# A change to a kernel

A Trainium2 kernel in Tile for eight cores. Each change is traced through the code before it is run; then its result is given, and at the end why.

## The inputs

From the reference program:

~~~python
D_MODEL = 1024
BATCH = 1
SEQ = 512
DEPTH = 1
CHUNK = 64
N_MEM = 256
RWKV_WIDTH = D_MODEL // 2
RWKV_HEAD = 64
RWKV_HEADS = RWKV_WIDTH // RWKV_HEAD
LORA_W = 32
LORA_A = 32
LORA_G = 96
LNX_EPS = 64e-5
SWA_WIDTH = D_MODEL - RWKV_WIDTH
SWA_HEAD = 64
SWA_Q_HEADS = SWA_WIDTH // SWA_HEAD
SWA_KV_HEADS = 2
SWA_REP = SWA_Q_HEADS // SWA_KV_HEADS
WINDOW = 128
WIN_CHUNKS = WINDOW // CHUNK
WIN = WIN_CHUNKS * CHUNK
N_BUCKETS = 32
MAX_DISTANCE = 128
MEM_HEADS = 4
MEM_HEAD = D_MODEL // MEM_HEADS
N_KEYS = 128
N_EXPERTS = N_KEYS * N_KEYS
PEER_HEADS = 8
PEER_TOPK = 16
PEER_DKEY = 256
PEER_HALF = PEER_DKEY // 2
PEER_BLOCK = 128
RMS_EPS = 1e-6
NEG_INF = -1e30
RWKV_SPLITS = (RWKV_WIDTH, RWKV_WIDTH, RWKV_WIDTH, LORA_W, LORA_A, LORA_G)
RWKV_COLS = sum(RWKV_SPLITS)
SWA_Q_COLS = SWA_Q_HEADS * SWA_HEAD
SWA_KV_COLS = SWA_KV_HEADS * SWA_HEAD
SWA_COLS = SWA_Q_COLS + 2 * SWA_KV_COLS
IN_COLS = RWKV_COLS + SWA_COLS
~~~

## The kernel

This version passes the check below. Parts that the changes do not touch are left out, as marked.

~~~python
import math
import ml_dtypes
import numpy as np
import concourse.bass as bass
from concourse import mybir
from concourse.kernels.custom_comms.mesh import (
    tile_mesh_allgather_device,
    tile_mesh_alltoall_device,
    tile_mesh_reducescatter_device,
)
DT = mybir.dt
BF, F, FR, I32 = DT.bfloat16, DT.float32, DT.float32r, DT.int32
OP = mybir.AluOpType
AF = mybir.ActivationFunctionType
AX = mybir.AxisListType
RG = [list(range(8))]
CORES = ("core_a", "core_b", "hbm")
CW = math.exp(-0.5)
BLOCKS = [(0, 1, 16), (1, 1, 8), (2, 2, 5), (4, 4, 3), (8, 8, 1)]
NC_ = sum(na * nb for _, na, nb in BLOCKS)
def input_shard_spec():
    c = CORES
    return {
        "w0": (None, c), "a0": (None, c), "k_k": (None, c), "k_a": (None, c),
        "lnx_w": (None, c), "lnx_b": (None, c), "r_k": (None, c, None),
        "w_up": (None, None, c), "a_up": (None, None, c), "g_up": (None, None, c),
        "sinks": (None, c), "rel_bias": (None, c),
        "expert_u": (None, c, None), "expert_v": (None, c, None),
    }
def _bucket(rel):
    half, max_exact = 16, 8
    n = abs(rel)
    if n < max_exact:
        b = n
    else:
        nf = np.float32(max(n, 1))
        v = np.log(nf / np.float32(max_exact)) / np.float32(math.log(128 / max_exact))
        b = min(max_exact + int(np.float32(v * np.float32(half - max_exact))), half - 1)
    return (half if rel > 0 else 0) + b
def _consts():
    i = np.arange(128)
    p, q = i[:, None], i[None, :]
    cols, off = [], {}
    def add(name, a):
        off[name] = (sum(c.shape[1] for c in cols), a.shape[1])
        cols.append(np.asarray(a, np.float32))
    add("mS", p < q)
    add("mI", p <= q)
    add("l1", (p == q + 1) & (p % 2 == 1))
    add("l1T", (q == p + 1) & (q % 2 == 1))
    for n in (2, 4, 8, 16, 32, 64):
        add(f"lv{n}", (p // n == q // n + 1) & ((p // n) % 2 == 1))
    add("iota", np.broadcast_to(q, (128, 128)))
    add("BD", p // 64 == q // 64)
    add("iota16", np.broadcast_to(np.arange(16)[None], (128, 16)))
    add("scan", np.broadcast_to((np.arange(256) % 128 != 0)[None], (128, 256)))
    add("J", p + q == 127)
# ... lines 58 to 75 left out
    add("pos", np.broadcast_to(pos, (128, NC_)))
    return np.concatenate(cols, 1), off
def kernel(tc, ins, outs, dbg=None):
    nc = tc.nc
    V, S, G, T, SY = nc.vector, nc.scalar, nc.gpsimd, nc.tensor, nc.sync
    def left(name):
        return tc.alloc_tile_pool(name=name, bufs=1, side="left", reuse_waits="tile")
    def right(name):
        return tc.alloc_tile_pool(name=name, bufs=1, side="right", reuse_waits="tile")
    def dump(name, ap):
        if dbg and name in dbg:
            SY.dma_start(out=dbg[name], in_=ap)
    pidS = SY.partition_id()
    PA = left("PA")
    PU = left("PU")
    PW = left("PW")
    R1 = right("R1")
    PP = tc.alloc_tile_pool(name="PP", bufs=1, space=bass.MemoryType.PSUM)
    def ps(shape, dt=F):
        return PP.tile(shape, dt, name="ps", tag="ps", bufs=4)
    def pb(shape, dt=F):
        return PP.tile(shape, dt, name="bg", tag="bg", bufs=2)
    def pc_(shape, dt=F):
        return PP.tile(shape, dt, name="cg", tag="cg", bufs=2)
    def pa(shape, dt, name):
        return PA.tile(shape, dt, name=name)
    def r1(shape, dt, name, tag=None, bufs=1):
        if tag is None:
            return R1.tile(shape, dt, name=name)
        return R1.tile(shape, dt, name=name, tag=tag, bufs=bufs)
    mhalf = pa([128, 8], F, "mhalf")
    G.memset(mhalf[:], -0.5)
    onesF = pa([128, 128], F, "onesF")
    V.memset(onesF[:], 1.0)
    onesR = pa([128, 128], FR, "onesR")
    V.tensor_copy(onesR[:], onesF[:])
    cblob, coff = _consts()
    ncol = cblob.shape[1]
    iddram = nc.inline_tensor(np.eye(128, dtype=ml_dtypes.bfloat16), name="kident")
    cdram = nc.inline_tensor(cblob.astype(ml_dtypes.bfloat16), name="kconst")
    idt = pa([128, 128], BF, "idt")
    SY.dma_start(out=idt[:], in_=iddram[:, :])
    identB = idt[:]
    x = ins["x"][0].rearrange("(n p) d -> n p d", p=128)
    xt = [PW.tile([128, 1024], BF, name=f"xt{n}", tag=f"Q{n}") for n in range(4)]
    for n in range(4):
        SY.dma_start(out=xt[n][:], in_=x[n])
    pstA = r1([32, 128], BF, "pstA")
    pstB = r1([7, 128], BF, "pstB")
    pstM = r1([4, 128], BF, "pstM")
    pstF = r1([8, 128], BF, "pstF")
    def put(eng, dst, row, lo, ap, n):
        f = ap.shape[0]
        src = ap.rearrange("(o f) -> o f", o=1).unsqueeze(1).to_broadcast([1, n, f])
        eng.dma_start(out=dst[row:row + 1, lo:lo + n * f].rearrange("o (h f) -> o h f", h=n), in_=src)
    mu = ins["mu_shift"][0]
    pidG = G.partition_id()
    put(G, pstM, 2, 0, mu[1600:1696], 1)
    put(G, pstM, 2, 96, mu[1536:1568], 1)
    put(G, pstM, 3, 0, mu[1568:1600], 4)
    put(G, pstM, 0, 0, mu[bass.ds(pidG * 64, 64)], 1)
    put(G, pstM, 0, 64, mu[bass.ds(pidG * 64 + 512, 64)], 1)
    put(G, pstM, 1, 0, mu[bass.ds(pidG * 64 + 1024, 64)], 2)
    lup = r1([128, 2, 64], BF, "lup")
    SY.dma_start(out=pstA[0:8, :], in_=ins["g_mix"][0].rearrange("(k p) -> k p", p=128))
    wst = PW.tile([128, 8, 544], BF, name="wst", tag="Qw")
    win = ins["w_in"][0]
    wi = win.rearrange("(k p) n -> p k n", p=128)
    SY.dma_start(out=wst[:, :, 0:160], in_=wi[:, :, 1536:1696])
    for j in (1, 0, 2):
        SY.dma_start(out=wst[:, :, 160 + 64 * j:224 + 64 * j], in_=wi[:, :, bass.ds(pidS * 64 + 512 * j, 64)])
    SY.dma_start(out=wst[:, :, 352:416], in_=wi[:, :, bass.ds(pidS * 64 + 1696, 64)])
    for j in range(2):
        SY.dma_start(out=wst[:, :, 416 + 64 * j:480 + 64 * j], in_=wi[:, :, bass.ds((pidS // 4) * 64 + 2208 + 128 * j, 64)])
    relb = r1([32, 1], BF, "relb")
    SY.dma_start(out=relb[:], in_=ins["rel_bias"][:, :])
    snk = r1([128, 1], BF, "snk")
    SY.dma_start(out=snk[:], in_=ins["sinks"][0:1, 0:1].to_broadcast([128, 1]))
    cst = pa([128, ncol], BF, "cst")
    SY.dma_start(out=cst[:], in_=cdram[:, :])
    for j, nm in enumerate(["g_mem", "g_memkv", "g_ffn"]):
        SY.dma_start(out=pstA[8 * j + 8:8 * j + 16, :], in_=ins[nm][0].rearrange("(k p) -> k p", p=128))
    SY.dma_start(out=pstF[:], in_=ins["g_final"].rearrange("(k p) -> k p", p=128))
    def C(name, lo=0, hi=None):
        o, w = coff[name]
        return cst[:, o + lo:o + (w if hi is None else hi)]
    identF = pa([128, 128], F, "identF")
    sq = r1([128, 1024], BF, "sq")
    ss = pa([128, 8], F, "ss")
    rs = pa([128, 8], F, "rs")
    bst = r1([128, 2, 2, 6], F, "bst")
    bmv = r1([128, 2, 2], F, "bmv")
    dgh = r1([128, 4, 128], BF, "dgh", "t2")
    dgl = r1([128, 4, 128], BF, "dgl", "t3")
    gmix = pa([128, 8], F, "gmix")
    wr = PW.tile([128, 8, 544], FR, name="wr", tag="A2")
    hT = PW.tile([128, 8, 512], FR, name="hT", tag="A1")
    prm = pa([128, 12], F, "prm")
    omu = pa([128, 4], F, "omu")
    hw = pa([128, 2], F, "hw")
    oka = pa([128, 1], F, "oka")
    gns = pa([128, 32], F, "gns")
    lupr = r1([128, 2, 64], FR, "lupr")
    def PR(i):
        return prm[:, i:i + 1]
    def gv(j):
        return gns[:, 8 * j:8 * j + 8]
    def bcast_rows(cols, n, alloc, eng=None):
        pbr = alloc([128, n * 128])
        for j in range(n):
            dg = r1([128, 128], FR, "dg", "dg", 3)
            (eng or V).tensor_scalar(dg[:], identF[:], cols[:, j:j + 1], None, OP.mult)
            T.matmul(pbr[:, j * 128:(j + 1) * 128], onesR[:], dg[:], start=True, stop=True)
        return pbr
    def wscale(eng, dst, src, w):
        g3 = gmix[:].unsqueeze(2).to_broadcast([128, 8, w])
        eng.tensor_tensor(wr[:, :, dst:dst + w], wst[:, :, src:src + w], g3, OP.mult)
    def proj(lo, hi, alloc):
        p = alloc([hi - lo, 512])
        for k in range(8):
            T.matmul(p[:], wr[:, k, lo:hi], hT[:, k, :], start=(k == 0), stop=(k == 7))
        return p
    def keep(p, muc, name, tag):
        a = r1([128, 512], F, name, tag)
        S.activation(a[:], p[:], AF.Copy, scale=omu[:, muc:muc + 1])
        return a
    def shift_stacked(p, a, b, muc, name):
        o = r1([128, 256], F, name)
        pr = slice(b, b + 64)
        G.tensor_copy(o[0:64, 0:1], a[pr, 0:1])
        V.scalar_tensor_tensor(o[0:64, 1:256], p[pr, 0:255], PR(7 + muc)[pr], a[pr, 1:256], OP.mult, OP.add)
        V.scalar_tensor_tensor(o[64:128, :], p[pr, 255:511], PR(7 + muc)[pr], a[pr, 256:512], OP.mult, OP.add)
        return o
    def st(name, dt=F, tag=None):
        return r1([128, 256], dt, name, tag)
    def c2(ap):
        return ap.rearrange("p (c t) -> p c t", c=2)
    ET = mybir.EngineType
    with tc.manual_schedule(engines={ET.PE, ET.Activation, ET.DVE, ET.Pool}):
        V.tensor_copy(identF[:], identB)
        pwm = pb([128, 512])
        for j in range(20):
            T.matmul(pwm[:, 128 * (j % 4):128 * (j % 4) + 128], identB, identB, start=True, stop=True)
        def cols(c):
            G.tensor_tensor(rs[:, c], rs[:, c], mhalf[:, 0:2], OP.pow)
        for n in (0, 2, 3):
            S.activation(sq[:], xt[n][:], AF.Square, accum_out=ss[:, n:n + 1])
        for h in range(2):
            V.bn_stats(bst[:, 0, h, :], xt[1][:, h * 512:h * 512 + 512])
        V.bn_aggr(bmv[:, 0, :], bst[:, 0])
        V.tensor_scalar(bmv[:, 0, 1:2], bmv[:, 0, 1:2], 1e-6, None, OP.add)
        V.scalar_tensor_tensor(rs[:, 1:2], bmv[:, 0, 0:1], bmv[:, 0, 0:1], bmv[:, 0, 1:2], OP.mult, OP.add)
        V.tensor_scalar(rs[:, 0:1], ss[:, 0:1], 1.0 / 1024, 1e-6, OP.mult, OP.add)
        cols(slice(0, 2))
        for n in (2, 3):
            V.tensor_scalar(rs[:, n:n + 1], ss[:, n:n + 1], 1.0 / 1024, 1e-6, OP.mult, OP.add)
        cols(slice(2, 4))
        for row, nm in enumerate(("w0", "a0", "k_k", "k_a")):
            put(G, pstB, row, 0, ins[nm][0], 2)
        put(G, pstB, 4, 0, ins["r_k"][0, 0], 2)
        put(G, pstB, 5, 0, ins["lnx_w"][0], 2)
        put(G, pstB, 6, 0, ins["lnx_b"][0], 2)
        G.dma_start(out=lup[96:128, 0, :], in_=ins["w_up"][0])
        G.dma_start(out=lup[0:32, 0, :], in_=ins["a_up"][0])
        G.dma_start(out=lup[0:96, 1, :], in_=ins["g_up"][0])
        pa_ = pc_([128, 8], BF)
        T.transpose(pa_[:], pstA[0:8, :], identB[0:8, 0:8])
        V.tensor_copy(gmix[:], pa_[:])
        for j in range(56):
            T.matmul(pwm[:, 128 * (j % 4):128 * (j % 4) + 128], identB, identB, start=True, stop=True)
        for n in range(4):
            V.tensor_scalar(dgh[:, n, :], identB, rs[:, n:n + 1], None, OP.mult)
            V.scalar_tensor_tensor(dgl[:, n, :], identF[:], rs[:, n:n + 1], dgh[:, n, :], OP.mult, OP.subtract)
        wscale(G, 512, 32, 32)
        wscale(G, 256, 288, 64)
        for k in range(8):
            pt = ps([128, 512])
            for n in range(4):
                T.matmul(pt[:, n * 128:(n + 1) * 128], xt[n][:, k * 128:(k + 1) * 128], dgh[:, n, :], start=True, stop=False)
                T.matmul(pt[:, n * 128:(n + 1) * 128], xt[n][:, k * 128:(k + 1) * 128], dgl[:, n, :], start=False, stop=True)
            if k in (0, 2, 3, 4, 6):
                S.copy(hT[:, k, :], pt[:])
            else:
                V.tensor_copy(hT[:, k, :], pt[:])
            if k == 0:
                wscale(V, 0, 64, 96)
                wscale(V, 96, 0, 32)
            if k == 2:
                wscale(V, 128, 160, 128)
        G.tensor_copy(lupr[96:128, 0, :], lup[96:128, 0, :])
        G.tensor_copy(lupr[0:32, 0, :], lup[0:32, 0, :])
        G.tensor_copy(lupr[0:96, 1, :], lup[0:96, 1, :])
        wscale(G, 320, 480, 64)
        wscale(G, 384, 352, 128)
        pp_ = pc_([128, 12], BF)
        T.transpose(pp_[:, 8:12], pstM[:], identB[:4, :4])
        V.tensor_copy(prm[:, 7:11], pp_[:, 8:12])
        V.tensor_scalar(omu[:], prm[:, 7:11], -1.0, 1.0, OP.mult, OP.add)
        pp2_ = pc_([128, 8], BF)
        T.transpose(pp2_[:, 0:7], pstB[:], identB[:7, :7])
        V.tensor_copy(prm[:, 0:7], pp2_[:, 0:7])
        V.tensor_scalar(hw[:], prm[:, 0:2], 0.5, None, OP.mult)
        V.tensor_scalar(oka[:], PR(3), -1.0, 1.0, OP.mult, OP.add)
        pg = proj(0, 128, ps)
        gw = r1([128, 512], F, "gw", "t2")
        lor = r1([128, 512], FR, "lor", "t4")
        sg = r1([96, 512], F, "sg", "t5")
        S.activation(gw[:], pg[:], AF.Copy, scale=omu[:, 2:3])
        V.scalar_tensor_tensor(gw[:, 1:512], pg[:, 0:511], PR(9), gw[:, 1:512], OP.mult, OP.add)
        S.activation(lor[96:128, :], gw[96:128, :], AF.Tanh)
        prk = proj(128, 256, ps)
        ark = keep(prk, 0, "ark", "t0")
        S.activation(sg[:], gw[0:96, :], AF.Tanh, scale=0.5)
        k_ = shift_stacked(prk, ark, 64, 0, "k_")
        pad = proj(512, 544, pb)
        BDR = r1([128, 128], FR, "BDR")
        G.tensor_copy(BDR[:], C("BD"))
        pz = ps([64, 512])
        T.matmul(pz[:], lupr[96:128, 0, :], lor[96:128, :], start=True, stop=True)
        adr = r1([32, 512], FR, "adr", "t3")
        kkr, k2 = st("kkr", tag="u2"), st("k2", FR, tag="u3")
        S.activation(k2[:], k_[:], AF.Square, scale=PR(2))
        S.activation(adr[:], pad[:], AF.Copy, scale=omu[0:32, 3:4])
        V.tensor_scalar(kkr[:], k_[:], PR(2), None, OP.mult)
        V.scalar_tensor_tensor(adr[:, 1:512], pad[:, 0:511], PR(10)[0:32], adr[:, 1:512], OP.mult, OP.add)
        sw, av, gT = st("sw"), st("av"), st("gT")
        for th in range(2):
            S.activation(sw[64 * th:64 * th + 64, :], pz[:, 256 * th:256 * th + 256], AF.Tanh, bias=hw[0:64, 0:1], scale=0.5)
        pv = proj(256, 384, ps)
        pk = pc_([128, 2, 2])
        for cc in range(2):
            T.matmul(pk[:, cc, :], k2[:, cc * 128:cc * 128 + 128], BDR[:, 0:128:64], start=True, stop=True)
        rn = r1([128, 4], F, "rn")
        V.tensor_scalar(rn[:].rearrange("p (h c) -> p c h", h=2), pk[:], 1e-24, None, OP.max)
        G.tensor_tensor(rn[:], rn[:], mhalf[:, 0:4], OP.pow)
        paa = ps([64, 512])
        T.matmul(paa[:], lupr[0:32, 0, :], adr[:], start=True, stop=True)
        for th in range(2):
            S.activation(av[64 * th:64 * th + 64, :], paa[:, 256 * th:256 * th + 256], AF.Tanh, bias=hw[0:64, 1:2], scale=0.5)
        V.tensor_scalar(sw[:], sw[:], 0.5, 0.5, OP.mult, OP.add)
        pq = proj(384, 512, pb)
        L, Lm = st("L", tag="u0"), st("Lm", tag="u1")
        V.tensor_tensor_scan(L[:], C("scan"), sw[:], 0.0, OP.mult, OP.add)
        P, Pm, Pi = st("P"), st("Pm"), st("Pi")
        S.activation(P[:], L[:], AF.Exp, scale=-CW)
        S.activation(Pi[:], L[:], AF.Exp, scale=CW)
        V.tensor_tensor(Lm[:], L[:], sw[:], OP.subtract)
        S.activation(Pm[:], Lm[:], AF.Exp, scale=-CW)
        rnb = bcast_rows(rn, 4, pc_, G)
        r_ = shift_stacked(prk, ark, 0, 0, "r_")
        kk = st("kk", tag="u5")
        for th in range(2):
            o = slice(64 * th, 64 * th + 64)
            V.tensor_tensor(kk[o, :], kkr[o, :], rnb[o, 256 * th:256 * th + 256], OP.mult)
        V.tensor_scalar(av[:], av[:], 0.5, 0.5, OP.mult, OP.add)
        AR = r1([128, 2, 2, 128], FR, "AR", "t0")
        BT, KT = r1([128, 2, 128], FR, "BT"), r1([128, 2, 128], FR, "KT")
        ap_ = st("ap_", tag="sw_")
        V.tensor_tensor(ap_[:], av[:], Pi[:], OP.mult)
        V.tensor_tensor(AR[:, :, 1, :], c2(r_[:]), c2(P[:]), OP.mult)
        V.scalar_tensor_tensor(AR[:, :, 0, :], c2(kk[:]), -1.0, c2(Pm[:]), OP.mult, OP.mult)
        V.tensor_tensor(BT[:], c2(kk[:]), c2(ap_[:]), OP.mult)
        V.tensor_scalar(lor[0:96, :], sg[:], 0.5, 0.5, OP.mult, OP.add)
        km, tmp = st("km"), st("tmp", tag="u6")
        S.activation(tmp[:], av[:], AF.Identity, scale=PR(3), bias=oka[:])
        BTf, KTf = BT[:].bitcast(F), KT[:].bitcast(F)
    av_ = keep(pv, 1, "av_", "t1")
    v_ = shift_stacked(pv, av_, 0, 1, "v_")
    vsT = r1([64, 512], BF, "vsT")
    S.copy(vsT[:], pv[64:128, :])
    qT = r1([64, 512], BF, "qT")
    ksT = r1([64, 512], BF, "ksT")
    S.activation(qT[:], pq[0:64, :], AF.Copy, scale=0.125)
    S.copy(ksT[:], pq[64:128, :])
    pgt = pb([64, 512])
    T.matmul(pgt[:], lupr[0:96, 1, :], lor[0:96, :], start=True, stop=True)
    for th in range(2):
        S.copy(gT[64 * th:64 * th + 64, :], pgt[:, 256 * th:256 * th + 256])
    V.tensor_tensor(km[:], k_[:], tmp[:], OP.mult)
    V.tensor_tensor(KT[:], c2(km[:]), c2(Pi[:]), OP.mult)
    pg_ = pc_([128, 32], BF)
    T.transpose(pg_[:], pstA[:], identB[:32, :32])
    V.tensor_copy(gns[:], pg_[:])
    pbv = pb([1, 384])
    T.matmul(pbv[:], relb[:], C("oh")[0:32, :], start=True, stop=True)
    bvec = r1([1, 384], F, "bvec")
    S.copy(bvec[:], pbv[:])
    bdr = nc.dram_tensor("bias_vec", [384], F)
    SY.dma_start(out=bdr[:].rearrange("(o f) -> o f", o=1), in_=bvec[:])
    han = r1([128, 256], F, "han")
    hsrc = bdr[0:383]
    SY.dma_start(out=han[:], in_=bass.AP(tensor=hsrc.tensor, offset=hsrc.offset, ap=[[1, 128], [1, 256]]))
    JF = r1([128, 128], F, "JF")
    G.tensor_copy(JF[:], C("J"))
    pbi = pb([128, 256])
    T.matmul(pbi[:], JF[:], han[:], start=True, stop=True)
    bias = r1([128, 256], F, "bias")
    V.tensor_tensor(bias[:], pbi[:], C("bmask"), OP.add)
    snf = r1([128, 1], F, "snf")
    V.tensor_copy(snf[:], snk[:])
    mld = PW.tile([128, 8, 512], BF, name="mld", tag="kvg")
    memt = mld[:, 0:4, :].rearrange("p a b -> p (a b)").rearrange("p (n d) -> p n d", n=2)
    wkv = mld[:, 4:8, :].rearrange("p a b -> p (a b)").rearrange("p (k n) -> p k n", k=8)
    SY.dma_start(out=memt, in_=ins["mem"][0].rearrange("(n p) d -> p n d", p=128))
    wk = ins["w_mkv"][0].rearrange("(k p) n -> p k n", p=128)
    SY.dma_start(out=wkv[:, :, 0:128], in_=wk[:, :, bass.ds(pidS * 128, 128)])
    SY.dma_start(out=wkv[:, :, 128:256], in_=wk[:, :, bass.ds(pidS * 128 + 1024, 128)])
    xo = pa([64, 1024], BF, "xo")
    SY.dma_start(out=xo[:], in_=ins["x"][0, bass.ds(pidS * 64, 64), :])
    wq0 = PW.tile([128, 4, 1024], BF, name="wq0", tag="Qw")
    wqs = ins["w_mq"][0].rearrange("(k p) n -> p k n", p=128)
    SY.dma_start(out=wq0[:], in_=wqs[:, 0:4, :])
    wq = [wq0[:, k, :] for k in range(4)]
    for k in range(4, 8):
        wqk = PW.tile([128, 1024], BF, name=f"wq{k}", tag=f"Q{k - 4}")
        SY.dma_start(out=wqk[:], in_=wqs[:, k, :])
        wq.append(wqk[:])
    uT = PU.tile([128, 8, 2048], BF, name="uT")
    eu = ins["expert_u"][0].rearrange("(i e) d -> i e d", e=128)
    AabT = r1([128, 4, 128], BF, "AabT")
    X0 = r1([128, 4, 128], BF, "X0")
    XT0 = r1([128, 4, 128], BF, "XT0")
    ArbT, AakT, ArkT = (r1([128, 4, 128], FR, n, t) for n, t in (("ArbT", "t1"), ("AakT", "t2"), ("ArkT", "t3")))
    def bc(m, n):
        return m.unsqueeze(1).to_broadcast([128, n, 128])
    p3s = []
    for th in range(2):
# ... lines 403 to 412 left out
        V.tensor_tensor(ArbT[:, cs, :], p2[:, :, 1, :], bc(C("mI"), 2), OP.mult)
    XTf = r1([128, 4, 128], FR, "XTf", "t4")
    Xc = [X0[:, 0:2, :], X0[:, 2:4, :]]
    XTc = [XT0[:, 0:2, :], XT0[:, 2:4, :]]
    for n in (2, 4, 8, 16, 32, 64):
        last, first = n == 64, n == 2
        for th in range(2):
            py = ps([128, 2, 128])
            for j in range(2):
                T.matmul(py[:, j, :], AabT[:, 2 * th + j, :], Xc[th][:, j, :], start=True, stop=not first)
                if first:
                    T.matmul(py[:, j, :], AabT[:, 2 * th + j, :], identB, start=False, stop=True)
            pxx = ps([128, 2, 2, 128])
            if not last:
                T.matmul(pxx[:, 0], identB, Xc[th], start=True, stop=False)
                if first:
                    T.matmul(pxx[:, 0], identB, bc(identB, 2), start=False, stop=False)
            Y = r1([128, 2, 128], BF, "Y", f"Ys{th}", 2)
            V.tensor_tensor(Y[:], py[:], bc(C(f"lv{n}"), 2), OP.mult)
            if not last:
                if first:
                    T.matmul(pxx[:, 0], identB, Y[:], start=False, stop=False)
                for j in range(2):
                    T.matmul(pxx[:, 0, j, :], XTc[th][:, j, :], Y[:, j, :], start=False, stop=(j == 1))
                Xn = r1([128, 2, 128], BF, "Xn", f"Xs{th}", 2)
                S.copy(Xn[:], pxx[:, 0])
                Xc[th] = Xn[:]
            for j in range(2):
                T.matmul(pxx[:, 1, j, :], Y[:, j, :], XTc[th][:, j, :], start=True, stop=not first)
                if first:
                    T.matmul(pxx[:, 1, j, :], Y[:, j, :], identB, start=False, stop=False)
                    T.matmul(pxx[:, 1, j, :], identB, identB, start=False, stop=True)
            if last:
                XTn = XTf[:, 2 * th:2 * th + 2, :]
            else:
                XTn = r1([128, 2, 128], BF, "XTn", f"XTs{th}", 2)[:]
            V.tensor_tensor(XTn, pxx[:, 1], XTc[th], OP.add)
            XTc[th] = XTn
    pgf = pc_([128, 128])
    T.matmul(pgf[:], C("sel8")[0:8, :], pstF[:], start=True, stop=True)
    gfin = pa([128, 128], BF, "gfin")
    S.copy(gfin[:], pgf[:])
    iotaX = pa([128, 128, 16], BF, "iotaX")
    G.tensor_copy(iotaX[:], C("iota").unsqueeze(2).to_broadcast([128, 128, 16]))
    i16X = pa([128, 16, 64], BF, "i16X")
    G.tensor_copy(i16X[:], C("iota16").unsqueeze(2).to_broadcast([128, 16, 64]))
    for th in range(2):
        o = slice(64 * th, 64 * th + 64)
        cs = slice(2 * th, 2 * th + 2)
        p3 = pb([128, 2, 2, 128])
        for cc in range(2):
            T.matmul(p3[:, cc], KT[o, cc, :], AR[o, cc], start=True, stop=True)
        V.tensor_tensor(AakT[:, cs, :], p3[:, :, 0, :], bc(C("mS"), 2), OP.mult)
        V.tensor_tensor(ArkT[:, cs, :], p3[:, :, 1, :], bc(C("mI"), 2), OP.mult)
    bh, kh = st("bh", tag="u0"), st("kh", tag="u1")
    for cc in range(2):
        s = slice(cc * 128, cc * 128 + 128)
        e = cc * 128 + 127
        S.activation(bh[:, s], BTf[:, cc, :], AF.Copy, scale=P[:, e:e + 1])
        S.activation(kh[:, s], KTf[:, cc, :], AF.Copy, scale=P[:, e:e + 1])
    def to_tok(src, dst):
        p = pb([128, 2, 128])
        for cc in range(2):
            T.transpose(p[:, cc, :], src(cc), identF[:])
        if dst is not None:
            S.copy(dst[:], p[:])
        return p
    vT = r1([128, 2, 128], FR, "vT", "u3")
    to_tok(lambda cc: v_[:, cc * 128:cc * 128 + 128], vT)
    W = r1([128, 4, 128], FR, "W", "t5")
    pat = to_tok(lambda cc: AR[:, cc, 0, :].bitcast(F), None)
    S.copy(W[:, :, 0:64].rearrange("p (h c) f -> p c h f", h=2), pat[:].rearrange("p c (h f) -> p c h f", h=2))
    bhT = r1([128, 2, 128], FR, "bhT", "u5")
    to_tok(lambda cc: bh[:, cc * 128:cc * 128 + 128], bhT)
    khT = r1([128, 2, 128], FR, "khT")
    to_tok(lambda cc: kh[:, cc * 128:cc * 128 + 128], khT)
    pav = pb([128, 4, 64])
# ... lines 490 to 498 left out
    for th in range(2):
        S.copy(rt0[:, 2 * th:2 * th + 2, :], AR[64 * th:64 * th + 64, :, 1, :].bitcast(F))
    rk = r1([128, 256], FR, "rk", "as_")
    V.scalar_tensor_tensor(rk[:], r_[:], PR(4), km[:], OP.mult, OP.mult)
    pbn = pb([128, 256])
    T.matmul(pbn[:], BDR[:], rk[:], start=True, stop=True)
    bv = st("bv", tag="u4")
    V.tensor_tensor(bv[:], pbn[:], v_[:], OP.mult)
    V.tensor_scalar(bv[:], bv[:], PR(6), None, OP.add)
    M = r1([128, 4, 128], FR, "M", "rsbM")
    Q = r1([64, 4, 64], FR, "Q")
    GT = r1([64, 4, 128], FR, "GT")
# ... lines 511 to 517 left out
    for c in range(3):
        th, cc = c // 2, c % 2
        f = slice(th * 64, th * 64 + 64)
        if c > 0:
            pqm = ps([64, 64])
            T.matmul(pqm[:], M[:, c, 0:64], bhT[:, cc, f], start=True, stop=True)
            V.scalar_tensor_tensor(Q[:, c, :], identF[0:64, 0:64], Pend[:, c:c + 1], pqm[:], OP.mult, OP.add)
        pz_ = ps([64, 64])
        T.matmul(pz_[:], bhT[:, cc, f], M[:, c, 64:128], start=True, stop=False)
        T.matmul(pz_[:], khT[:, cc, f], vT[:, cc, f], start=False, stop=(c == 0))
        if c > 0:
            T.matmul(pz_[:], Q[:, c, :], Zs[c][:], start=False, stop=True)
        z = r1([64, 64], FR, f"Z{c}")
        V.tensor_copy(z[:], pz_[:])
        Zs.append(z)
# ... lines 533 to 539 left out
    for c in range(4):
        th, cc = c // 2, c % 2
        f = slice(th * 64, th * 64 + 64)
        T.matmul(po[:, c, :], ArbT[:, c, :], M[:, c, 64:128], start=True, stop=False)
        T.matmul(po[:, c, :], ArkT[:, c, :], vT[:, cc, f], start=False, stop=(c == 0))
        if c > 0:
            T.matmul(po[:, c, :], GT[:, c, :], Zs[c][:], start=False, stop=True)
        V.bn_stats(bs[:, c, :], po[:, c, :])
        V.bn_aggr(mv[:, c, :], bs[:, c, :])
    on = r1([128, 2, 2, 64], F, "on", "u2")
# ... lines 550 to 554 left out
    def b4(ap):
        return ap.rearrange("p (h c) -> p h c", h=2).unsqueeze(3).to_broadcast([128, 2, 2, 64])
    V.tensor_tensor(on3, po4, b4(mv[:, :, 0]), OP.subtract)
    V.tensor_tensor(on3, on3, b4(rv[:]), OP.mult)
    pot = ps([128, 2, 128])
    for cc in range(2):
        T.transpose(pot[:, cc, :], on[:, cc, :, :].rearrange("p h f -> p (h f)"), identF[:])
    ya = st("ya", tag="u6")
    V.scalar_tensor_tensor(ya[:], pot[:].rearrange("p c t -> p (c t)"), PR(5), bv[:], OP.mult, OP.add)
    V.tensor_tensor(ya[:], ya[:], gT[:], OP.mult)
    ysend = pa([128, 8, 2, 64], BF, "ysend")
    yrecv = pa([128, 8, 2, 64], BF, "yrecv")
    yh = st("yh", BF)
    S.copy(yh[:], ya[:])
    for th in range(2):
        o = slice(64 * th, 64 * th + 64)
        def s4(ap):
            return ap[o, :].rearrange("p (s t) -> p s t", s=4)
# ... lines 573 to 575 left out
    for n in range(4):
        T.transpose(pvs[:, n, :], vsT[:, n * 128:(n + 1) * 128], identB[0:64, 0:64])
    vs = r1([128, 4, 64], BF, "vs")
    S.copy(vs[:], pvs[:])
    lg = r1([128, 4, 256], F, "lg")
    G.memset(lg[:, 0, 0:128], -1e30)
    for pr in range(2):
        pl = pb([128, 2, 256])
        for j in range(2):
            n = 2 * pr + j
            lo = 128 if n == 0 else 0
            T.matmul(pl[:, j, lo:256], qT[:, n * 128:(n + 1) * 128], ksT[:, n * 128 - 128 + lo:n * 128 + 128], start=True, stop=True)
            V.tensor_tensor(lg[:, n, lo:], pl[:, j, lo:], bias[:, lo:], OP.add)
# ... lines 589 to 598 left out
    for n in range(4):
        S.activation(pbb[:, n, :], lg[:, n, :], AF.Copy, scale=mx[:, 4, n:n + 1])
    pT = r1([128, 4, 2, 128], BF, "pT")
    for pr in range(2):
        ppt = pb([128, 2, 2, 128], BF)
        for j in range(2):
            for h in range(2):
                T.transpose(ppt[:, j, h, :], pbb[:, 2 * pr + j, h * 128:(h + 1) * 128], identB)
        S.copy(pT[:, 2 * pr:2 * pr + 2], ppt[:])
    pot2 = pb([128, 4, 128])
    for n in range(4):
        h0 = 1 if n == 0 else 0
        for h in range(h0, 2):
            T.matmul(pot2[64:128, n, :], vs[:, n - 1 + h, :], pT[:, n, h, :], start=(h == h0), stop=(h == 1))
# ... lines 613 to 621 left out
    def flip(un, dst):
        pt = pc_([128, 8, 128], BF)
        for k in range(8):
            T.transpose(pt[:, k, :], un[:, k * 128:(k + 1) * 128], identB)
        for h in range(2):
            S.copy(dst[:, 4 * h:4 * h + 4, :], pt[:, 4 * h:4 * h + 4, :])
    def expand_u(lo, hi):
        for i in range(lo, hi):
            un = PU.tile([128, 1024], BF, name="un", tag="un", bufs=3)
            SY.dma_start(out=un[:], in_=eu[i])
            flip(un, uT[:, :, i * 128:(i + 1) * 128])
# ... lines 633 to 637 left out
    mrb = r1([128, 256], F, "mrb")
    S.copy(mrb[:], bcast_rows(rs[:, 4:6], 2, pc_)[:])
    mw = PW.tile([128, 2, 8, 256], FR, name="mw", tag="A2")
    mT, wkvr = mw[:, 0], mw[:, 1]
    for k in range(0, 8, 2):
        pt = pc_([128, 2, 256], BF)
        for kk2 in range(2):
            for n in range(2):
                T.transpose(pt[:, kk2, n * 128:(n + 1) * 128], memt[:, n, (k + kk2) * 128:(k + kk2 + 1) * 128], identB)
        for kk2 in range(2):
            S.activation(mT[:, k + kk2, :], pt[:, kk2, :], AF.Copy, scale=gv(2)[:, k + kk2:k + kk2 + 1])
    G.tensor_copy(wkvr, wkv)
    pkT = pc_([128, 256])
    for k in range(8):
        T.matmul(pkT[:], wkvr[:, k, 0:128], mT[:, k, :], start=(k == 0), stop=(k == 7))
    pvm = pc_([128, 2, 128])
    for n in range(2):
        for k in range(8):
            T.matmul(pvm[:, n, :], mT[:, k, n * 128:(n + 1) * 128], wkvr[:, k, 128:256], start=(k == 0), stop=(k == 7))
    kvs = pa([128, 768], BF, "kvs")
    kvg = PW.tile([128, 8, 768], BF, name="kvg", tag="kvg")
    kf = r1([128, 256], F, "kf")
# ... lines 660 to 664 left out
    tile_mesh_allgather_device(tc, kvg[:], kvs[:], "R p f -> S p R f", replica_groups=RG)
    xoT = pa([128, 8, 64], F, "xoT")
    pxo = pc_([128, 8, 64], BF)
    for k in range(8):
        T.transpose(pxo[:, k, :], xo[:, k * 128:(k + 1) * 128], identB[0:64, 0:64])
    S.copy(xoT[:], pxo[:])
    expand_u(7, 16)
    skT = PU.tile([128, 16, 128], BF, name="skT")
    sks = ins["sub_keys"][0].rearrange("h p k d -> k (h p) d")
    for j in range(2):
        un = PU.tile([128, 1024], BF, name="un", tag="un", bufs=3)
        SY.dma_start(out=un[:].rearrange("k (a d) -> k a d", a=8), in_=sks[:, 8 * j:8 * j + 8, :])
        flip(un, skT[:, 8 * j:8 * j + 8, :])
    wo = PW.tile([128, 8, 1024], BF, name="wo", tag="A1")
    SY.dma_start(out=wo[0:64], in_=ins["w_out"][0, 0:512].rearrange("(c p) n -> p c n", p=64))
    SY.dma_start(out=wo[64:128], in_=ins["w_out"][0, 512:1024].rearrange("(c p) n -> p c n", p=64))
    R1.release()
    R3 = right("R3")
    wm = R3.tile([128, 8, 1024], BF, name="wm", tag="wm")
    G.tensor_copy(wm[0:1, 0, 0:1], yrecv[0:1, 0, 0, 0:1])
    SY.dma_start(out=wm[:], in_=ins["w_mo"][0].rearrange("(k p) n -> p k n", p=128))
    wpsrc = ins["w_pq"][0].rearrange("(k p) n -> p k n", p=128)
    wp = []
    for j in range(2):
        w = R3.tile([128, 8, 1024], BF, name=f"wp{j}", tag=f"W{j}")
        G.tensor_copy(w[0:1, 0, 0:1], yrecv[0:1, 0, 0, 0:1])
        SY.dma_start(out=w[:], in_=wpsrc[:, :, j * 1024:(j + 1) * 1024])
        wp.append(w)
    def p2(shape, dt, name, tag=None, bufs=1):
        if tag is None:
            return R3.tile(shape, dt, name=name)
        return R3.tile(shape, dt, name=name, tag=tag, bufs=bufs)
    def norm_rstd(xT, n, alloc):
        sqr = p2([128, 8, 64], FR, "sqr", "sqr")
        S.activation(sqr[:, :, 0:n], xT, AF.Square)
        p = alloc([n, 2])
        for k in range(8):
            T.matmul(p[:], sqr[:, k, 0:n], onesR[:, 0:2], start=(k == 0), stop=(k == 7))
# ... lines 703 to 705 left out
        dgn = p2([64, 64], F, "dgn", "dgn")
        G.tensor_scalar(dgn[0:n, 0:n], identF[0:n, 0:n], rt1[0:n], None, OP.mult)
        pr = alloc([128, n])
        T.matmul(pr[:], onesF[0:n, :], dgn[0:n, 0:n], start=True, stop=True)
        ri = p2([128, 64], F, "ri", "ri")
        V.tensor_copy(ri[:, 0:n], pr[:])
        return ri[:, 0:n].unsqueeze(1).to_broadcast([128, 8, n])
    def hilo(src, tag):
        hl = p2([128, 2, 8, 64], BF, "hl" + tag, tag)
        S.copy(hl[:, 0], src)
        V.tensor_tensor(hl[:, 1], src, hl[:, 0], OP.subtract)
        return hl
    def gain(xT, gj):
        xg = p2([128, 8, 64], F, "xg", "xg")
        V.tensor_tensor(xg[:], xT[:], gv(gj).unsqueeze(2).to_broadcast([128, 8, 64]), OP.mult)
        return xg
    pw = ps([128, 8, 64])
    for m in range(8):
        for c in range(8):
            for h in range(2):
                T.matmul(pw[:, m, :], wo[:, c, m * 128:(m + 1) * 128], yrecv[:, c, h, :], start=(c == 0 and h == 0), stop=(c == 7 and h == 1))
    x1 = pa([128, 8, 64], F, "x1")
    V.tensor_tensor(x1[:], pw[:], xoT[:], OP.add)
    dump("x1", x1[:].rearrange("p k t -> p (k t)"))
    h2l = hilo(gain(x1, 1)[:], "hlA")
    pqq = ps([128, 8, 64])
    for m in range(8):
        for k in range(8):
            for h in range(2):
                T.matmul(pqq[:, m, :], wq[k][:, m * 128:(m + 1) * 128], h2l[:, h, k, :], start=(k == 0 and h == 0), stop=(k == 7 and h == 1))
    ri2 = norm_rstd(x1[:], 64, pb)
    qs = p2([128, 8, 64], F, "qs", "qs", 2)
# ... lines 738 to 740 left out
    for hd in range(4):
        hp = hd % 2
        first = True
        for half in range(2):
            c = 2 * hd + half
            for a, b in ((0, 0), (0, 1), (1, 0)):
                T.matmul(plg[64 * hp:64 * hp + 64, hd // 2, :], ql[:, a, c, :], kvg[:, c, 256 * b:256 * b + 256],
                         start=first, stop=(half == 1 and a == 1))
                first = False
    mm = p2([128, 8], F, "mm")
    V.tensor_reduce(mm[:, 0:2], plg[:], AX.X, OP.max)
    V.tensor_scalar(mm[:, 2:4], mm[:, 0:2], -1.0 / 16, None, OP.mult)
    pex = p2([128, 2, 256], F, "pex", "sI")
    for j in range(2):
        S.activation(pex[:, j, :], plg[:, j, :], AF.Exp, bias=mm[:, 2 + j:3 + j], scale=1.0 / 16, accum_out=mm[:, 4 + j:5 + j])
    V.reciprocal(mm[:, 6:8], mm[:, 4:6])
    pbf = p2([128, 2, 256], BF, "pbf", "eq")
# ... lines 758 to 760 left out
    for j in range(2):
        for n in range(2):
            T.transpose(ptp[:, j, n, :], pbf[:, j, n * 128:(n + 1) * 128], identB)
    PT = p2([128, 2, 2, 128], BF, "PT", "xg")
    V.tensor_copy(PT[:], ptp[:])
# ... lines 766 to 774 left out
    for m in range(8):
        for k in range(8):
            T.matmul(pmo[:, m, :], wm[:, k, m * 128:(m + 1) * 128], oT[:, k, :], start=(k == 0), stop=(k == 7))
    x2 = pa([128, 8, 64], F, "x2")
    V.tensor_tensor(x2[:], pmo[:], x1[:], OP.add)
    dump("x2", x2[:].rearrange("p k t -> p (k t)"))
    PW.release()
    PG = left("PG")
# ... lines 783 to 785 left out
    ri3 = norm_rstd(x2[:], 64, pb)
    tsend = pa([128, 512], BF, "tsend")
    V.tensor_tensor(tsend[:].rearrange("p (k t) -> p k t", k=8), xg3[:], ri3, OP.mult)
    tg = PG.tile([128, 8, 512], BF, name="tg")
# ... lines 790 to 802 left out
    iotaI = p2([128, 128], I32, "iotaI")
    G.tensor_copy(iotaI[:], C("iota"))
    posI = p2([128, NC_], I32, "posI")
    G.tensor_copy(posI[:], C("pos"))
# ... lines 807 to 873 left out
    NPC, TP = 4, 16
    ohb = p2([128, 2, 2, 128, TP], BF, "ohb", "wm")
    gr = PG.tile([128, NPC, 8, 16, TP], BF, name="gr")
    for pc in range(NPC):
        oh = ohb[:, pc % 2]
        def tb(q):
            return rtT[:, q, pc * TP:(pc + 1) * TP].unsqueeze(1).to_broadcast([128, 128, TP])
# ... lines 881 to 883 left out
        gsd = PG.tile([128, 8, 16, TP], BF, name="gsd", tag="gsd", bufs=2)
# ... lines 885 to 893 left out
    for j in range(2):
        w = R3.tile([128, 8, 1024], BF, name=f"ev{j}", tag=f"W{j}")
        G.tensor_copy(w[0:1, 0, 0:1], tg[0:1, 0, 0:1])
        SY.dma_start(out=w[:], in_=evs[:, 8 * j:8 * j + 8, :])
        ev.append(w)
    gl = PG.tile([128, NPC, 16, 8, TP], BF, name="gl")
# ... lines 900 to 911 left out
    def gate(pc):
        V.tensor_tensor(gl[:, pc], gl[:, pc], gr[:, pc].rearrange("p s i t -> p i s t"), OP.mult)
    def vgroup(pc, d):
        hf, m = d // 4, d % 4
        if d == 0:
            ods[pc] = PG.tile([128, 8, TP, 8], BF, name="od", tag="od", bufs=2)
# ... lines 918 to 925 left out
        if d == 7:
            rsds[pc] = PG.tile([128, 8, 8 * TP], BF, name="rsd", tag="rsd", bufs=2)
            tile_mesh_alltoall_device(tc, rsds[pc][:], ods[pc][:].rearrange("p s t m -> p s (t m)"), replica_groups=RG)
    def total(pc):
        pT = pTs[pc] = pb([128, 128])
        T.matmul(pT[:], x2t[:, pc * TP:(pc + 1) * TP, :].rearrange("p t m -> p (t m)"), identF[:], start=True, stop=False)
        for s in range(8):
            T.matmul(pT[:], rsds[pc][:, s, :], identB, start=False, stop=(s == 7))
        sqo = PG.tile([128, 128], F, name="sqo")
        ssf = PG.tile([128, 1], F, name="ssf", tag="ssf", bufs=2)
        S.activation(sqo[:], pT[:], AF.Square, accum_out=ssf[:])
        pTs[pc] = (pT, ssf)
    def finish(pc):
        pT, ssf = pTs[pc]
        pss = pc_([128, 1])
        T.matmul(pss[:], B8F[:], ssf[:], start=True, stop=True)
        rtf = PG.tile([128, 1], F, name="rtf", tag="rtf", bufs=2)
        V.tensor_scalar(rtf[:], pss[:], 1.0 / 1024, 1e-6, OP.mult, OP.add)
        G.tensor_tensor(rtf[:], rtf[:], mhalf[:, 0:1], OP.pow)
        fo = PG.tile([128, 128], BF, name="fo", tag="fo", bufs=2)
        V.scalar_tensor_tensor(fo[:], pT[:], rtf[:], gfin[:], OP.mult, OP.mult)
        fg = PG.tile([128, 8, 128], BF, name="fg", tag="fg", bufs=2)
        tile_mesh_allgather_device(tc, fg[:], fo[:], "R p f -> S p R f", replica_groups=RG)
        SY.dma_start(out=out3[pc], in_=fg[:])
# ... lines 950 to 968 left out
~~~

## The check

Each version is built for the chip and then run in the instruction-level simulator with its race detector on. The run must end, and the outputs must be finite and agree with the reference within bounds. A version can fail by a data race, a semaphore race, a deadlock, NaN or inf, wrong values, a read of memory that it has not written, or a refusal by the build. The simulator fills memory that was never written with NaN and refuses most reads of bytes that still belong to an earlier tile. Tile gives a tile its slot at its first write; tiles of one tag take their slots in the order in which the code first writes them, while other ready work may be reordered; a deadlock over slots is found when the kernel is built.

## Change 1, to the kernel above

~~~diff
--- before.py
+++ after.py
@@ -147,6 +147,9 @@
     SY.dma_start(out=wst[:, :, 352:416], in_=wi[:, :, bass.ds(pidS * 64 + 1696, 64)])
     for j in range(2):
         SY.dma_start(out=wst[:, :, 416 + 64 * j:480 + 64 * j], in_=wi[:, :, bass.ds((pidS // 4) * 64 + 2208 + 128 * j, 64)])
+    SY.dma_start(out=lup[96:128, 0, :], in_=ins["w_up"][0])
+    SY.dma_start(out=lup[0:32, 0, :], in_=ins["a_up"][0])
+    SY.dma_start(out=lup[0:96, 1, :], in_=ins["g_up"][0])
     relb = r1([32, 1], BF, "relb")
     SY.dma_start(out=relb[:], in_=ins["rel_bias"][:, :])
     snk = r1([128, 1], BF, "snk")
@@ -180,11 +183,14 @@
         return prm[:, i:i + 1]
     def gv(j):
         return gns[:, 8 * j:8 * j + 8]
-    def bcast_rows(cols, n, alloc, eng=None):
+    def bcast_rows(cols, n, alloc, eng=False):
         pbr = alloc([128, n * 128])
         for j in range(n):
             dg = r1([128, 128], FR, "dg", "dg", 3)
-            (eng or V).tensor_scalar(dg[:], identF[:], cols[:, j:j + 1], None, OP.mult)
+            if eng and j % 2:
+                S.activation(dg[:], identF[:], AF.Copy, scale=cols[:, j:j + 1])
+            else:
+                V.tensor_scalar(dg[:], identF[:], cols[:, j:j + 1], None, OP.mult)
             T.matmul(pbr[:, j * 128:(j + 1) * 128], onesR[:], dg[:], start=True, stop=True)
         return pbr
     def wscale(eng, dst, src, w):
@@ -202,7 +208,7 @@
     def shift_stacked(p, a, b, muc, name):
         o = r1([128, 256], F, name)
         pr = slice(b, b + 64)
-        G.tensor_copy(o[0:64, 0:1], a[pr, 0:1])
+        V.tensor_copy(o[0:64, 0:1], a[pr, 0:1])
         V.scalar_tensor_tensor(o[0:64, 1:256], p[pr, 0:255], PR(7 + muc)[pr], a[pr, 1:256], OP.mult, OP.add)
         V.scalar_tensor_tensor(o[64:128, :], p[pr, 255:511], PR(7 + muc)[pr], a[pr, 256:512], OP.mult, OP.add)
         return o
@@ -227,27 +233,24 @@
         V.scalar_tensor_tensor(rs[:, 1:2], bmv[:, 0, 0:1], bmv[:, 0, 0:1], bmv[:, 0, 1:2], OP.mult, OP.add)
         V.tensor_scalar(rs[:, 0:1], ss[:, 0:1], 1.0 / 1024, 1e-6, OP.mult, OP.add)
         cols(slice(0, 2))
+        pa_ = pc_([128, 8], BF)
+        T.transpose(pa_[:], pstA[0:8, :], identB[0:8, 0:8])
+        V.tensor_copy(gmix[:], pa_[:])
         for n in (2, 3):
             V.tensor_scalar(rs[:, n:n + 1], ss[:, n:n + 1], 1.0 / 1024, 1e-6, OP.mult, OP.add)
         cols(slice(2, 4))
         for row, nm in enumerate(("w0", "a0", "k_k", "k_a")):
             put(G, pstB, row, 0, ins[nm][0], 2)
+        wscale(G, 512, 32, 32)
+        wscale(G, 256, 288, 64)
         put(G, pstB, 4, 0, ins["r_k"][0, 0], 2)
         put(G, pstB, 5, 0, ins["lnx_w"][0], 2)
         put(G, pstB, 6, 0, ins["lnx_b"][0], 2)
-        G.dma_start(out=lup[96:128, 0, :], in_=ins["w_up"][0])
-        G.dma_start(out=lup[0:32, 0, :], in_=ins["a_up"][0])
-        G.dma_start(out=lup[0:96, 1, :], in_=ins["g_up"][0])
-        pa_ = pc_([128, 8], BF)
-        T.transpose(pa_[:], pstA[0:8, :], identB[0:8, 0:8])
-        V.tensor_copy(gmix[:], pa_[:])
-        for j in range(56):
+        for j in range(36):
             T.matmul(pwm[:, 128 * (j % 4):128 * (j % 4) + 128], identB, identB, start=True, stop=True)
         for n in range(4):
             V.tensor_scalar(dgh[:, n, :], identB, rs[:, n:n + 1], None, OP.mult)
             V.scalar_tensor_tensor(dgl[:, n, :], identF[:], rs[:, n:n + 1], dgh[:, n, :], OP.mult, OP.subtract)
-        wscale(G, 512, 32, 32)
-        wscale(G, 256, 288, 64)
         for k in range(8):
             pt = ps([128, 512])
             for n in range(4):
@@ -262,11 +265,13 @@
                 wscale(V, 96, 0, 32)
             if k == 2:
                 wscale(V, 128, 160, 128)
+        wscale(G, 320, 480, 64)
+        wscale(G, 384, 352, 128)
         G.tensor_copy(lupr[96:128, 0, :], lup[96:128, 0, :])
         G.tensor_copy(lupr[0:32, 0, :], lup[0:32, 0, :])
         G.tensor_copy(lupr[0:96, 1, :], lup[0:96, 1, :])
-        wscale(G, 320, 480, 64)
-        wscale(G, 384, 352, 128)
+        BDR = r1([128, 128], FR, "BDR")
+        G.tensor_copy(BDR[:], C("BD"))
         pp_ = pc_([128, 12], BF)
         T.transpose(pp_[:, 8:12], pstM[:], identB[:4, :4])
         V.tensor_copy(prm[:, 7:11], pp_[:, 8:12])
@@ -288,8 +293,6 @@
         S.activation(sg[:], gw[0:96, :], AF.Tanh, scale=0.5)
         k_ = shift_stacked(prk, ark, 64, 0, "k_")
         pad = proj(512, 544, pb)
-        BDR = r1([128, 128], FR, "BDR")
-        G.tensor_copy(BDR[:], C("BD"))
         pz = ps([64, 512])
         T.matmul(pz[:], lupr[96:128, 0, :], lor[96:128, :], start=True, stop=True)
         adr = r1([32, 512], FR, "adr", "t3")
@@ -321,7 +324,7 @@
         S.activation(Pi[:], L[:], AF.Exp, scale=CW)
         V.tensor_tensor(Lm[:], L[:], sw[:], OP.subtract)
         S.activation(Pm[:], Lm[:], AF.Exp, scale=-CW)
-        rnb = bcast_rows(rn, 4, pc_, G)
+        rnb = bcast_rows(rn, 4, pc_, True)
         r_ = shift_stacked(prk, ark, 0, 0, "r_")
         kk = st("kk", tag="u5")
         for th in range(2):
@@ -338,6 +341,12 @@
         V.tensor_scalar(lor[0:96, :], sg[:], 0.5, 0.5, OP.mult, OP.add)
         km, tmp = st("km"), st("tmp", tag="u6")
         S.activation(tmp[:], av[:], AF.Identity, scale=PR(3), bias=oka[:])
+        iotaX = pa([128, 128, 16], BF, "iotaX")
+        G.tensor_copy(iotaX[:], C("iota").unsqueeze(2).to_broadcast([128, 128, 16]))
+        i16X = pa([128, 16, 64], BF, "i16X")
+        G.tensor_copy(i16X[:], C("iota16").unsqueeze(2).to_broadcast([128, 16, 64]))
+        JF = r1([128, 128], F, "JF")
+        G.tensor_copy(JF[:], C("J"))
         BTf, KTf = BT[:].bitcast(F), KT[:].bitcast(F)
     av_ = keep(pv, 1, "av_", "t1")
     v_ = shift_stacked(pv, av_, 0, 1, "v_")
@@ -365,8 +374,6 @@
     han = r1([128, 256], F, "han")
     hsrc = bdr[0:383]
     SY.dma_start(out=han[:], in_=bass.AP(tensor=hsrc.tensor, offset=hsrc.offset, ap=[[1, 128], [1, 256]]))
-    JF = r1([128, 128], F, "JF")
-    G.tensor_copy(JF[:], C("J"))
     pbi = pb([128, 256])
     T.matmul(pbi[:], JF[:], han[:], start=True, stop=True)
     bias = r1([128, 256], F, "bias")
@@ -452,10 +459,6 @@
     T.matmul(pgf[:], C("sel8")[0:8, :], pstF[:], start=True, stop=True)
     gfin = pa([128, 128], BF, "gfin")
     S.copy(gfin[:], pgf[:])
-    iotaX = pa([128, 128, 16], BF, "iotaX")
-    G.tensor_copy(iotaX[:], C("iota").unsqueeze(2).to_broadcast([128, 128, 16]))
-    i16X = pa([128, 16, 64], BF, "i16X")
-    G.tensor_copy(i16X[:], C("iota16").unsqueeze(2).to_broadcast([128, 16, 64]))
     for th in range(2):
         o = slice(64 * th, 64 * th + 64)
         cs = slice(2 * th, 2 * th + 2)
~~~

### Trace

1. The diff, in order:
   - Three `lup` loads go from `G.dma_start` inside the manual block to `SY.dma_start` ahead of `relb`.
   - `bcast_rows` takes a flag. When it is set, odd `j` uses `S.activation` and even `j` uses `V.tensor_scalar` (tag `dg`, 3 slots).
   - The one-column copy in `shift_stacked` goes from `G` to `V`.
   - `pa_`/`gmix` (tag `cg`) moves ahead of the second pair of `rs` columns.
   - `wscale(G, 512, ...)` and `wscale(G, 256, ...)` move between the `pstB` puts.
   - The warm-up loop falls from 56 to 36 matmuls on `pwm`.
   - `wscale(G, 320, ...)` and `wscale(G, 384, ...)` move ahead of the `lupr` copies, and `BDR` moves to just after those copies.
   - `iotaX`, `i16X` and `JF` move to the end of the manual block.

2. `lup` loads. `lup = r1([128, 2, 64], BF, "lup")` stands before the `pstA` load, so the name exists at the new place. The three destinations are [96:128, 0], [0:32, 0] and [0:96, 1], which do not overlap. The readers are the `lupr` copies of the same three slices; rows 32 to 95 of plane 0 are written by nobody and read by nobody. Could a queue without cast refuse them? The Trainium skill (DMA: Bandwidth & Descriptors) ties casts to GpSimd. Every visible input loaded through `SY` lands in a BF tile without a cast: `w_in`, `rel_bias`, `sinks`, `g_mix`. The printed code gives no separate dtype for `w_up`, `a_up` or `g_up`; bf16 is the reading consistent with the rest. The loads need no partition id, since the shard spec already splits the last axis to 64. The RAW edge to `G.tensor_copy(lupr[...])` comes from the tile access history, whichever queue issues.

3. `bcast_rows`, call with `True`, n = 4. Slots:
   - j=0: `V` writes slot 0, matmul into columns 0:128.
   - j=1: `S` writes slot 1, columns 128:256.
   - j=2: `V` writes slot 2, columns 256:384.
   - j=3: `S` writes slot 0 again, after the matmul of j=0.

   Can the wait at j=3 close a cycle? `S` holds dg1, then dg3. Matmul 0 needs dg0 from `V`, which needs `rn` from the Pool power and the earlier `V` code. Matmul 0 precedes dg3 in code, and nothing before it on PE needs a later `S` instruction. The dependence runs forward only.

4. Legality of the `S` form: `S.activation(dg[:], identF[:], AF.Copy, scale=cols[:, j:j + 1])`. The scale is a [128, 1] fp32 column of `rn`; `keep` uses the same operand form with `omu`. The output is FR, as with `S.activation(k2[:], ...)`. The product is the diagonal value times 1, zero elsewhere, with bias 0. No value changes. The other printed caller, `bcast_rows(rs[:, 4:6], 2, pc_)`, passes no flag, gets `False` and stays on `V`. No printed call still passes an engine object.

5. Neighbours on `S`: before dg1 come the `P`, `Pi` and `Pm` exponentials; after dg3 comes `tmp`. `Pm` needs `Lm` from `V`, and on `V` the `Lm` subtraction stands before dg0. No inversion there.

6. `shift_stacked`: `V.tensor_copy(o[0:64, 0:1], a[pr, 0:1])`. For `k_`, pr is 64:128, so the input starts at partition 64 and the output at 0. Is that move legal on VectorE? The following `V.scalar_tensor_tensor(o[0:64, 1:256], p[pr, 0:255], ...)` moves 64 to 0 in the same way. The quadrant hazard in the Trainium skill's VectorE page concerns an instruction with two SBUF tensor inputs; the copy has one. The column written is 0, and the next writes cover 1:256 and rows 64:128, so all of `o` is still filled. The source `a` is the complete `keep` result from `S`, an SBUF tile.

7. `gmix`. The transpose reads `pstA[0:8, :]`, written by the `g_mix` load on `SY`, long before in code. PE now waits for it after the first 20 `pwm` matmuls rather than after the later work. Does anything the load needs hang on PE? The load waits on nothing. `V.tensor_copy(gmix[:], pa_[:])` then waits on PE, and PE before that point needs only `identB`. The `cg` order stays `pa_`, `pp_`, `pp2_`, `pk`, `rnb`, so the two slots rotate as before.

8. `wscale(G, 512, 32, 32)` reads wst 32:64, inside the load of 0:160. `wscale(G, 256, 288, 64)` reads 288:352, the j=2 load at 160+128. Both read `gmix`, now written earlier in code. Pool order is `cols`, `cols`, four puts, two scales, three puts. The scales wait on `SY` loads and on `V`. Does `V` up to `gmix` wait on any Pool instruction standing after the scales? `V` there does the `bn` work, `rs[:, 0:2]` and `gmix`, with no Pool result used. Later `V` builds `dgh` from `rs`, finished by the two `cols`, which precede the scales. The late three puts feed only `pstB`, whose transpose comes much later; it waits for all seven rows.

9. The later scales: destinations 320:384 and 384:512 from wst 480:544 and 352:480, all covered by loads (352:416, 416:480, 480:544). With 0:96, 96:128, 128:256, 256:320 and 512:544, every column 0:544 of `wr` is written before its `proj`. `proj(0, 128)` needs none of the moved ones.

10. Warm-up: 36 trips still use columns 0 to 511 of `pwm`, each with `start=True, stop=True`; nothing reads `pwm`. The count affects clock warmth only.

11. `BDR`, `JF`, `iotaX` and `i16X`. Each is created once, the old creation is removed in the same diff, and shapes and pools are unchanged, so the space is equal. Their sources are `cst` columns, loaded by `SY` before the block; the queue does not depend on Pool. `BDR` is read at `pk` and at `pbn`, both after the new write. `JF` is read by `T.matmul(pbi[:], JF[:], han[:])`, later. All are untagged beyond their own names, so no earlier tenant of a slot has to retire. `iotaX` is 128·16·2 = 4096 bytes a partition in `PA`, as before.

12. Could the large Pool copies at the end of the block starve something? On Pool they follow the `rn` power; the old Pool `dg` work is gone. No instruction inside the block waits on these copies, so they can only delay other work. The SWDGE descriptor starvation described by the Trainium skill is a delay too, not a loss.

13. Left out: uses of `iotaX` and `i16X`, and parts of `_consts`; the hunks do not alter those readers, and the writes now come earlier.

14. Weighing. No moved read precedes its writer, every new operand has a legal engine and memory, and the in-order engines meet their waits in forward code order. The riskiest new access is `S` writing dg3 into slot 0, closed by the matmul of j=0 standing earlier on PE. A small doubt remains over the dtype of the LoRA loads on `SY`. The forecast is a pass.

Verdict before the run: it passes the check (chance of passing: 93 in 100).

### Result

The version passed the check.

## Why change 1 passed

A near version read memory that it had not written, or went out of bounds:

~~~text
concourse.bass_interp.WorkerFailure: Worker process crashed during simulation: 1 (exit code 1), 2 (exit code 1), 3 (exit code 1), 4 (exit code 1), 5 (exit code 1), 6 (exit code 1), 7 (exit code 1), 8 (exit code 1)
Worker 1 raised RuntimeError: Attempt to read data for sbuf tensor gmix_170 (id: 31) accessed memory that's uninitialized
(The other workers' errors are in this exception's `raised`, and on stderr.)
~~~

From that version to this one:

~~~diff
--- before.py
+++ after.py
@@ -234,4 +234,7 @@
         V.tensor_scalar(rs[:, 0:1], ss[:, 0:1], 1.0 / 1024, 1e-6, OP.mult, OP.add)
         cols(slice(0, 2))
+        pa_ = pc_([128, 8], BF)
+        T.transpose(pa_[:], pstA[0:8, :], identB[0:8, 0:8])
+        V.tensor_copy(gmix[:], pa_[:])
         for n in (2, 3):
             V.tensor_scalar(rs[:, n:n + 1], ss[:, n:n + 1], 1.0 / 1024, 1e-6, OP.mult, OP.add)
@@ -244,7 +247,4 @@
         put(G, pstB, 5, 0, ins["lnx_w"][0], 2)
         put(G, pstB, 6, 0, ins["lnx_b"][0], 2)
-        pa_ = pc_([128, 8], BF)
-        T.transpose(pa_[:], pstA[0:8, :], identB[0:8, 0:8])
-        V.tensor_copy(gmix[:], pa_[:])
         for j in range(36):
             T.matmul(pwm[:, 128 * (j % 4):128 * (j % 4) + 128], identB, identB, start=True, stop=True)
~~~

The risky move is `wscale(G, 512, 32, 32)` and `wscale(G, 256, 288, 64)`, hoisted between the `pstB` puts. `wscale` multiplies by `g3 = gmix[:]...`, so `gmix` must be written earlier in the code. The change also hoists `T.transpose(pa_[:], pstA[0:8, :], ...)` and `V.tensor_copy(gmix[:], pa_[:])` to just after `cols(slice(0, 2))`, ahead of both scales.

The near version differs only in those three lines: there they stand after the last `pstB` put. It stopped with "Attempt to read data for sbuf tensor gmix_170 ... uninitialized". The message names the tensor but not the reading instruction; by the diff it is likely the 512 scale, the first reader in code order.

The deciding rule comes from the dependency tracking of earlier accesses, borne out by the message: a read is ordered only after writes that the code has already issued. A later write gives the earlier read no producer to wait for. In the kernel before the change, `gmix` was written before the first `wscale`, which protected it.

On a chip. No chip run of this version is shown, and a pass in the simulator leaves that open.

The trace in hindsight. The forecast was right. Step 8 decided it: both scales "read `gmix`, now written earlier in code", which rests on the move in step 7. Step 14 ranked slot 0 of `dg` as the riskiest access; the near run shows that `gmix` was the sharper edge, though the trace had covered it. Step 7 lists the `cg` order without `pg_` and later tiles, which holds for the block only. The result settles the doubt of step 2 about the dtype of the LoRA loads on `SY`: the build took them. That step rested on a guess, since the dtypes are not printed. One clause of step 7 is false: PE does not wait for `pstA` sooner than it did, because in the kernel before the change the transpose into `pa_` already stood directly after the first 20 `pwm` matmuls on PE. What the hoist moves is the `gmix` copy on `V`, now ahead of the second pair of `rs` columns, and its place in code order before the two scales. The forecast does not rest on that clause.

To carry over. When a compute call is moved up through a helper, list the tiles that the helper reads from outside its arguments, such as `gmix` in `wscale`, and check that each is written earlier in code than the new call.
